# A change to a kernel

A Trainium2 kernel in Tile for eight cores. Each change is traced through the code before it is run; then its result is given, and at the end why.

## The inputs

From the reference program:

~~~python
D_MODEL = 1024
BATCH = 1
SEQ = 512
DEPTH = 2
GRID_W = 64
CTX_LEN = 256
HEAD_DIM = 64
NORM_EPS = 1e-6
ROPE_BASE = 10000.0
POOL_WIDTH = 512
POOL_GROUPS = 4
POOL_WINDOWS = (2, 4, 8, 16)
POOL_GROUP_W = POOL_WIDTH // POOL_GROUPS
NA_HEADS = 8
NA_KH = 8
NA_KW = 16
NA_QC = 16
NA_KC = 32
SWA_HEADS = 8
SWA_KV_HEADS = 2
SWA_WINDOW = 128
SWA_BLOCK = 128
PEER_HEADS = 8
PEER_NKEYS = 128
PEER_EXPERTS = PEER_NKEYS * PEER_NKEYS
PEER_DKEY = 256
PEER_TOPK = 16
PEER_CHUNK = 128
NA_WIDTH = NA_HEADS * HEAD_DIM
SWA_Q_WIDTH = SWA_HEADS * HEAD_DIM
SWA_KV_WIDTH = SWA_KV_HEADS * HEAD_DIM
OFF_KN = 0
OFF_VN = OFF_KN + NA_WIDTH
OFF_KW = OFF_VN + NA_WIDTH
OFF_VW = OFF_KW + SWA_KV_WIDTH
CTX_KV_COLS = OFF_VW + SWA_KV_WIDTH
OFF_QN = CTX_KV_COLS
OFF_QW = OFF_QN + NA_WIDTH
OFF_A = OFF_QW + SWA_Q_WIDTH
OFF_G = OFF_A + POOL_WIDTH
IN_COLS = OFF_G + 3 * D_MODEL
kernel_name = 'hybrid_pool_natten_swa_peer_dit'
_drawn_inputs = setup_float32
def setup_float32(seed: int = 0) -> dict:
    key = jax.random.key(0)
    ks = jax.random.split(key, 24)
    f32 = jnp.float32
    nrm = lambda k, shape, s: jax.random.normal(k, shape, f32) * s
    return {
        'x': nrm(ks[0], (BATCH, SEQ, D_MODEL), 1.0),
        'c': nrm(ks[1], (BATCH, D_MODEL), 1.0),
        'ctx': nrm(ks[2], (BATCH, CTX_LEN, D_MODEL), 1.0),
        'c_ctx': nrm(ks[3], (D_MODEL,), 1.0),
        'ada_w': nrm(ks[4], (DEPTH, D_MODEL, 6 * D_MODEL), D_MODEL ** -0.5),
        'ada_b': nrm(ks[5], (DEPTH, 6 * D_MODEL), 0.02),
        'norm1_g': 1.0 + nrm(ks[6], (DEPTH, D_MODEL), 0.02),
        'norm2_g': 1.0 + nrm(ks[7], (DEPTH, D_MODEL), 0.02),
        'w_in': nrm(ks[8], (DEPTH, D_MODEL, IN_COLS), D_MODEL ** -0.5),
        'pool_w': nrm(ks[9], (DEPTH, POOL_GROUPS, POOL_GROUP_W, POOL_GROUP_W), POOL_GROUP_W ** -0.5),
        'pool_scale': 1.0 + nrm(ks[10], (DEPTH, POOL_WIDTH), 0.1),
        'na_rpb': nrm(ks[11], (DEPTH, NA_HEADS, 2 * NA_KH - 1, 2 * NA_KW - 1), 0.1),
        'swa_sink': nrm(ks[12], (DEPTH, SWA_HEADS), 0.5),
        'w_branch_a': nrm(ks[13], (DEPTH, POOL_WIDTH, D_MODEL), POOL_WIDTH ** -0.5),
        'w_branch_b': nrm(ks[14], (DEPTH, NA_WIDTH, D_MODEL), NA_WIDTH ** -0.5),
        'w_branch_c': nrm(ks[15], (DEPTH, SWA_Q_WIDTH, D_MODEL), SWA_Q_WIDTH ** -0.5),
        'w_out': nrm(ks[16], (DEPTH, D_MODEL, D_MODEL), D_MODEL ** -0.5),
        'peer_wq': nrm(ks[17], (DEPTH, D_MODEL, PEER_HEADS * PEER_DKEY), D_MODEL ** -0.5),
        'peer_keys': nrm(ks[18], (DEPTH, PEER_HEADS, 2, PEER_NKEYS, PEER_DKEY // 2), (PEER_DKEY // 2) ** -0.5),
        'peer_u': nrm(ks[19], (DEPTH, PEER_EXPERTS, D_MODEL), D_MODEL ** -0.5),
        'peer_v': nrm(ks[20], (DEPTH, PEER_EXPERTS, D_MODEL), 0.5),
        'final_g': 1.0 + nrm(ks[21], (D_MODEL,), 0.02),
    }
def setup_float32(seed=0):
    import zlib
    import numpy as np
    out = dict(_drawn_inputs(seed))
    spreads = {}
    factors = {'swa_sink': 8.0, 'final_g': 7.55, 'na_rpb': 2.688}
    for name, (base, spread) in spreads.items():
        noise = np.random.default_rng([zlib.crc32(name.encode()), seed]).standard_normal(out[name].shape)
        drawn = base * np.exp(spread * noise) if base else spread * noise
        out[name] = __import__('jax').numpy.asarray(drawn.astype(out[name].dtype))
    for name, factor in factors.items():
        out[name] = (out[name] * factor).astype(out[name].dtype)
    return out
def setup_inputs():
    return {k: jnp.asarray(v).astype(jnp.bfloat16) for k, v in setup_float32(0).items()}
~~~

## The kernel

This version passes the check below. Parts that the changes do not touch are left out, as marked.

~~~python
import ml_dtypes
import numpy as np
import concourse.bass as bass
from concourse import mybir
from concourse.kernels.custom_comms.mesh import tile_mesh_allgather_device, tile_mesh_alltoall_device
RG = [list(range(8))]
ALL = ("core_a", "core_b", "hbm")
A = mybir.AluOpType
AF = mybir.ActivationFunctionType
X = mybir.AxisListType.X
BF = mybir.dt.bfloat16
F16 = mybir.dt.float16
F32 = mybir.dt.float32
I32 = mybir.dt.int32
U16 = mybir.dt.uint16
EPS = 1e-6
NEG = -1e30
def input_shard_spec():
    return {
        "x": (None, ALL, None),
        "ctx": (None, ALL, None),
        "ada_w": (None, None, ALL),
        "ada_b": (None, ALL),
        "na_rpb": (None, ALL, None, None),
        "swa_sink": (None, ALL),
        "peer_wq": (None, None, ALL),
        "peer_keys": (None, ALL, None, None, None),
        "peer_u": (None, ALL, None),
        "peer_v": (None, ALL, None),
    }
def _consts():
    c = {}
    c["ident"] = np.eye(128, dtype=np.float16)
    c["iota"] = np.tile(np.repeat(np.arange(128, dtype=np.float16), 16)[None], (128, 1))
    c["iota16"] = np.tile(np.tile(np.arange(16, dtype=np.float16), 16)[None], (128, 1))
# ... lines 36 to 45 left out
    R = np.zeros((128, 128), np.float16)
    for m in range(64):
        if m % 32 < 16:
            R[64 + m + 16, 64 + m] = -1
        else:
            R[64 + m - 16, 64 + m] = 1
    c["rot"] = R
# ... lines 53 to 55 left out
    B = np.zeros((31, 127), np.float16)
# ... lines 57 to 61 left out
    cc = np.arange(64)[:, None]
    st = np.clip(cc - 8, 0, 48)
    k = np.arange(64)[None]
    c["cmask"] = np.tile(np.where((k >= st) & (k < st + 16), 0.0, NEG).astype(np.float32), (2, 1))
    bands = np.zeros((8, 128, 5, 144), np.float32)
    for r in range(8):
        w = (2, 4, 8, 16)[r // 2]
        for T, blks in ((512, (0, 1, 3)), (256, (0, 1))):
            for bi, b in enumerate(blks):
                slot = bi if T == 512 else 3 + bi
                for pp in range(128):
                    tp = 128 * b + pp
                    for j in range(144):
                        tt = 128 * b - 8 + j
                        if 0 <= tt < T:
                            lo, hi = min(max(tt - w // 2, 0), T), min(max(tt - w // 2 + w, 0), T)
                            v = (1.0 / (hi - lo)) if lo <= tp < hi else 0.0
                            bands[r, pp, slot, j] = v - (1.0 if tp == tt else 0.0)
    c["band"] = bands.astype(np.float16)
    return c
def kernel(tc, ins, outs):
    nc = tc.nc
    out = outs[0]
    V, S, T, G = nc.vector, nc.scalar, nc.tensor, nc.gpsimd
# ... lines 86 to 89 left out
    with es:
        const = es.enter_context(tc.sbuf_pool(name="const", bufs=1))
        wk = es.enter_context(tc.sbuf_pool(name="wk", bufs=1))
        psS = es.enter_context(tc.psum_pool(name="psS", bufs=2))
        psM = es.enter_context(tc.psum_pool(name="psM", bufs=2))
        psT = es.enter_context(tc.psum_pool(name="psT", bufs=2))
        def mmt(shape, dt=F32):
            return psM.tile(shape, dt, name="pm", tag="pm")
        def trt(shape, dt):
            return psT.tile(shape, dt, name="pt", tag="pt")
        evn = [0]
        def evac(o, i):
            evn[0] += 1
            if evn[0] % 2:
                S.copy(o, i)
            else:
                V.tensor_copy(o, i)
        def load(name, shape, dt, src, pool=const):
            t = pool.tile(shape, dt, name=name)
            nc.sync.dma_start(out=t[:], in_=src)
            return t
        SYNC = mybir.DependencyInfo(mybir.DependencyClass.Sync, mybir.DependencyReason.DATA)
        def dma(o, i, after=None):
            d = nc.sync.dma_start(out=o, in_=i)
            if after is not None:
                tc.add_manual_dep(d.ins, after.ins.name, SYNC, reason="load issued behind an exchange")
            return d
        utp = es.enter_context(tc.sbuf_pool(name="utp", bufs=1))
        rows0 = const.tile([28, 128], BF, name="rows0")
        rows1 = const.tile([48, 128], BF, name="rows1")
        dma(rows0[0:8, :], ins["c"][0].rearrange("(k p) -> k p", p=128))
        dma(rows0[8:16, :], ins["c_ctx"].rearrange("(k p) -> k p", p=128))
        dma(rows0[16:28, :], ins["ada_b"].rearrange("l (k p) -> (l k) p", p=128))
        ident = load("ident", [128, 128], F16, cn["ident"][:])
        xn = wk.tile([96, 1024], BF, name="xn")
        dma(xn[0:64, :], ins["x"][0])
        dma(xn[64:96, :], ins["ctx"][0])
        aw = utp.tile([128, 2, 8, 768], BF, name="aw", tag="vt")
        def load_aw(l, after=None):
            for hf in range(2):
                dma(aw[:, l, 4 * hf:4 * hf + 4, :],
                    ins["ada_w"][l, 512 * hf:512 * hf + 512, :].rearrange("(k p) c -> p k c", p=128), after)
        load_aw(0)
        dma(rows1[0:16, :], ins["norm1_g"].rearrange("l (k p) -> (l k) p", p=128))
# ... lines 134 to 137 left out
        def load_wz(l, which, after=None):
            if l not in wzs:
                wzs[l] = utp.tile([128, 8, 832], BF, name="wz", tag="ut")
            t = wzs[l]
            win = ins["w_in"][l]
            grp = (pid // 4) * 64
            mine = pid * 64
            segs = {"qk": ((0, 1280, 64, mine), (64, 1792, 64, mine), (128, 0, 64, mine), (192, 1024, 64, grp)),
                    "va": ((256, 512, 64, mine), (320, 1152, 64, grp), (384, 2304, 64, mine)),
                    "g0": ((448, 2816, 128, pid * 128),), "g1": ((576, 3840, 128, pid * 128),),
                    "g2": ((704, 4864, 128, pid * 128),)}[which]
            for (a, off, w, sc) in segs:
                dma(t[:, :, a:a + w], win[:, bass.ds(sc + off, w)].rearrange("(k p) c -> p k c", p=128), after)
        load_wz(0, "qk")
        rot = load("rot", [128, 128], F16, cn["rot"][:])
        rope = load("rope", [128, 4, 512], F16, cn["rope"][:])
        identb = const.tile([128, 128], BF, name="identb")
        V.tensor_copy(identb[:], ident[:])
        p = trt([128, 28], BF)
        T.transpose(p[:], rows0[:], identb[0:28, 0:28])
        cols0 = const.tile([128, 28], F32, name="cols0")
        V.tensor_copy(cols0[:], p[:])
        th = const.tile([128, 16], F32, name="th")
        S.activation(th[:], cols0[:, 0:16], AF.Tanh, scale=0.5)
        V.tensor_scalar(out=th[:], in0=th[:], scalar1=0.5, scalar2=0.5, op0=A.mult, op1=A.add)
        sil = const.tile([128, 8, 2], F16, name="sil")
# ... lines 164 to 166 left out
        def ada(l):
            pm = mmt([128, 6, 2])
            for b in range(6):
                for k in range(8):
                    T.matmul(pm[:, b, :], lhsT=aw[:, l, k, 128 * b:128 * b + 128], rhs=sil[:, k, :],
                             start=(k == 0), stop=(k == 7))
            ml = const.tile([128, 6, 2], F32, name="ml%d" % l)
            V.tensor_tensor(out=ml[:], in0=pm[:],
                            in1=cols0[:, 16 + 6 * l:22 + 6 * l].unsqueeze(2).to_broadcast([128, 6, 2]), op=A.add)
            ma = const.tile([128, 8, 12], F32, name="ma%d" % l)
            tile_mesh_allgather_device(tc, ma[:], ml[:].rearrange("p a b -> p (a b)"), "R P F -> S P R F", replica_groups=RG)
            modall[l] = ma[:].rearrange("p r (b v) -> p (r b) v", v=2)
        xT = const.tile([128, 8, 96], F32, name="xT")
        for hf in range(2):
            p = trt([128, 4, 96], BF)
            for k in range(4):
                T.transpose(p[:, k, :], xn[:, 128 * (4 * hf + k):128 * (4 * hf + k) + 128], identb[0:96, 0:96])
            V.tensor_copy(xT[:, 4 * hf:4 * hf + 4, :], p[:])
        ada(0)
        p = trt([128, 48], BF)
        T.transpose(p[:], rows1[:], identb[0:48, 0:48])
        cols1 = const.tile([128, 48], F32, name="cols1")
        V.tensor_copy(cols1[:], p[:])
        onesr = const.tile([1, 128], BF, name="onesr")
        V.memset(onesr[:], 1.0)
        mean = const.tile([128, 128], BF, name="mean")
        V.memset(mean[:], 1.0 / 1024)
        def mods(l):
            m = modall[l]
            r = {}
            for nm, s, g in (("A1", 1, cols1[:, 8 * l:8 * l + 8]), ("A2", 4, cols1[:, 16 + 8 * l:24 + 8 * l])):
                t = wk.tile([128, 8, 2], F32, name=nm, tag=nm)
# ... lines 199 to 201 left out
            t = wk.tile([128, 8, 2], F32, name="G1", tag="G1")
# ... lines 203 to 206 left out
        def rstd(n):
            sq = wk.tile([128, 8, 96], BF, name="sq", tag="sq")
            S.activation(sq[:, 0:5, 0:n], xT[:, 0:5, 0:n], AF.Square)
            V.tensor_tensor(out=sq[:, 5:8, 0:n], in0=xT[:, 5:8, 0:n], in1=xT[:, 5:8, 0:n], op=A.mult)
            pm = mmt([128, 96])
            for k in (5, 6, 7, 0, 1, 2, 3, 4):
                T.matmul(pm[:, 0:n], lhsT=mean[:], rhs=sq[:, k, 0:n], start=(k == 5), stop=(k == 4))
            v = wk.tile([128, 96], F32, name="nv", tag="nv")[:, 0:n]
            y = wk.tile([128, 96], F32, name="ny", tag="ny")[:, 0:n]
            t = wk.tile([128, 96], F32, name="nt", tag="nt")[:, 0:n]
            V.tensor_scalar(out=v, in0=pm[:, 0:n], scalar1=EPS, scalar2=None, op0=A.add)
            V.tensor_scalar(out=t.bitcast(I32), in0=v.bitcast(I32), scalar1=1, scalar2=None, op0=A.logical_shift_right)
            V.tensor_scalar(out=y.bitcast(I32), in0=t.bitcast(I32), scalar1=-1.0, scalar2=float(0x5f3759df), op0=A.mult, op1=A.add)
            for _ in range(2):
                V.tensor_tensor(out=t, in0=y, in1=y, op=A.mult)
                V.scalar_tensor_tensor(out=t, in0=t, scalar=-0.5, in1=v, op0=A.mult, op1=A.mult)
                V.scalar_tensor_tensor(out=y, in0=t, scalar=1.5, in1=y, op0=A.add, op1=A.mult)
            return y
        def norm_mod(n, Am, Bm, o):
            r = rstd(n)
            xa = wk.tile([128, 8, 96], F32, name="xa", tag="xa")
            for (k0, k1) in ((5, 8), (0, 5)):
                V.tensor_tensor(out=xa[:, k0:k1, 0:n], in0=xT[:, k0:k1, 0:n],
                                in1=r.unsqueeze(1).to_broadcast([128, k1 - k0, n]), op=A.mult)
            for k in (5, 0, 6, 1, 7, 2, 3, 4):
                for v, (a, b) in enumerate(((0, 64), (64, n))):
                    if b > a:
                        if k >= 5:
                            S.activation(o[:, k, a:b], xa[:, k, a:b], AF.Identity, scale=Am[:, k, v:v + 1], bias=Bm[:, k, v:v + 1])
                        else:
                            V.tensor_scalar(out=o[:, k, a:b], in0=xa[:, k, a:b], scalar1=Am[:, k, v:v + 1],
                                            scalar2=Bm[:, k, v:v + 1], op0=A.mult, op1=A.add)
        def add_gated(dst, src, g, t0, n, N, w):
            for v, (a, b) in enumerate(((0, 64), (64, N))):
                a, b = max(a, t0), min(b, t0 + n)
                if b > a:
                    tmp = wk.tile([128, 8, 64], F32, name="tmp", tag="tmp", bufs=2)
                    V.tensor_tensor(out=tmp[:, 0:w, 0:b - a], in0=src[:, :, a - t0:b - t0],
                                    in1=g[:, :, v:v + 1].to_broadcast([128, w, b - a]), op=A.mult)
                    V.tensor_tensor(out=dst[:, :, a:b], in0=dst[:, :, a:b], in1=tmp[:, 0:w, 0:b - a], op=A.add)
        wts = {}
        def load_side(l, what, after=None):
            d = wts.setdefault(l, {})
            if what == "br":
                for nm in ("w_branch_a", "w_branch_b", "w_branch_c"):
                    t = wk.tile([128, 4, 128], BF, name=nm, tag=nm)
                    srcw = ins[nm][l, :, bass.ds(pid * 128, 128)]
                    dma(t[:], srcw.rearrange("(g p) c -> p g c", p=128) if nm == "w_branch_a"
                        else srcw.rearrange("(n q) c -> n q c", q=4), after)
                    d[nm] = t
                t = wk.tile([128, 4, 128], BF, name="pw", tag="pw")
                dma(t[:], ins["pool_w"][l].rearrange("g c e -> c g e"), after)
                d["pw"] = t
            elif what == "rp":
                t = wk.tile([15, 31], BF, name="rp", tag="rp")
                dma(t[:], ins["na_rpb"][l, 0], after)
                d["rp"] = t
            else:
                t = wk.tile([128, 8, 256], BF, name="wq", tag="wq")
                dma(t[:], ins["peer_wq"][l].rearrange("(k p) c -> p k c", p=128), after)
                d["wq"] = t
                t = wk.tile([128, 2, 128], BF, name="kn_", tag="kn_")
# ... lines 269 to 271 left out
        for l in range(2):
            last = l == 1
            N = 64 if last else 96
            NT = 8 * N
            with tc.sbuf_pool(name="mix%d" % l, bufs=1) as mx:
                M = mods(l)
                if l == 0:
# ... lines 279 to 281 left out
                    def cload(name, shape, dt, src):
                        t = const.tile(shape, dt, name=name)
                        dma(t[:], src, first)
                        return t
# ... lines 286 to 288 left out
                    sink = const.tile([1, 2], BF, name="sink")
# ... lines 290 to 292 left out
                hT = wk.tile([128, 8, 96], F16, name="hT", tag="hT")
                norm_mod(96, M["A1"], M["B1"], hT)
                hA = wk.tile([128, 8, 8, 96], F16, name="hA", tag="hA")
                tile_mesh_allgather_device(tc, hA[:].rearrange("p r k t -> p r (k t)"), hT[:].rearrange("p k t -> p (k t)"),
                                           "R P F -> S P R F", replica_groups=RG)
                def proj_qk(w):
                    pm = mmt([128, 8, 64])
                    for k in range(8):
                        mi_ = T.matmul(pm[:], lhsT=wa[:, k, 128 * w:128 * w + 128], rhs=hA[:, :, k, 0:64], start=(k == 0), stop=(k == 7))
                        zf.append(mi_)
                    return pm
                zf = []
                def hmain(k):
                    return hA[:, :, k, 0:64]
                def hctx(k):
                    return hA[:, :, k, 64:96]
                QK = mx.tile([128, 2, 768], F16, name="QK")
                for w in range(2):
                    pm = proj_qk(w)
                    raw = mx.tile([128, 512], F16, name="raw", tag="raw", bufs=2)
# ... lines 313 to 315 left out
                    u = mx.tile([128, 512], F16, name="u", tag="u", bufs=2)
# ... lines 317 to 325 left out
                if l == 0:
                    for g in ("g0", "g1", "g2"):
                        load_wz(0, g, z0)
                    band = const.tile([128, 5, 144], F16, name="band")
# ... lines 330 to 333 left out
                def load_un(ch):
                    dma(uns[ch][:], ins["peer_u"][l, 256 * ch:256 * ch + 256, :].rearrange("(e p) d -> p e d", p=128), z0)
                def more_un():
                    ch = len(uns)
                    if ch < 8:
                        uns.append(mx.tile([128, 2, 1024], BF, name="un", tag="un", bufs=6))
                        load_un(ch)
                for _ in range(2):
                    more_un()
                vt_ = mx.tile([128, 6, 3, 64], F16, name="vt_")
                hC = mx.tile([128, 8, 768], F16, name="hC", tag="big")
# ... lines 345 to 353 left out
                gt = mx.tile([128, 3, 8, 96], F16, name="gt")
# ... lines 355 to 364 left out
                wo = mx.tile([128, 8, 1024], BF, name="wo", tag="big")
# ... lines 366 to 370 left out
                if l == 0:
                    load_side(0, "q", z0)
                    iota = const.tile([128, 128, 16], F16, name="iota")
                    dma(iota[:], cn["iota"][:].rearrange("p (j t) -> p j t", t=16), z0)
                    iota16 = const.tile([128, 16, 16], F16, name="iota16")
# ... lines 376 to 378 left out
                rpT = mx.tile([31, 15], BF, name="rpT")
                V.tensor_copy(rpT[:], p[:])
                Tt = mx.tile([128, 14, 64], BF, name="Tt")
# ... lines 382 to 394 left out
                NQ = 512 if last else 768
                obs = [mx.tile([64, 768], F16, name="ob%d" % b) for b in range(3)]
                def softmax(sp, lo, hi, P):
                    nm = mx.tile([128, 1], F32, name="nm", tag="nm", bufs=4)
                    z = mx.tile([128, 1], F32, name="z", tag="z", bufs=4)
                    V.tensor_reduce(out=nm[:], in_=sp[:, lo:hi], axis=X, op=A.max, negate=True)
                    S.activation(P[:, lo:hi], sp[:, lo:hi], AF.Exp, bias=nm[:], accum_out=z[:])
                    V.reciprocal(z[:], z[:])
                    V.tensor_scalar(out=P[:, lo:hi], in0=P[:, lo:hi], scalar1=z[:], scalar2=None, op0=A.mult)
                def attend(br, qi, keys):
                    r0 = 64 * br
                    q0 = 128 * qi
                    sp = psS.tile([128, 1024], F32, name="sp", tag="sp")
                    P = mx.tile([128, 772], F16, name="P", tag="P", bufs=2)
                    return r0, q0, sp, P
                def qk(sp, r0, q0, a, k0, n, stop):
                    T.matmul(sp[:, a:a + n], lhsT=QK[r0:r0 + 64, 0, q0:q0 + 128], rhs=QK[r0:r0 + 64, 1, k0:k0 + n],
                             start=True, stop=stop)
                def pv_(br, P, q0, blocks):
                    nb = len(blocks)
                    pt = trt([128, 6, 128], F16)
                    for i, (a, kt) in enumerate(blocks):
                        T.transpose(pt[:, i, :], P[:, a:a + 128], ident[:])
                    PT = mx.tile([128, 6, 128], F16, name="PT", tag="PT", bufs=2)
                    evac(PT[:, 0:nb, :], pt[:, 0:nb, :])
                    po = mmt([64, 128])
                    for i, (a, kt) in enumerate(blocks):
                        T.matmul(po[:], lhsT=vt_[:, kt, br, :], rhs=PT[:, i, :], start=(i == 0), stop=(i == nb - 1))
                    evac(obs[br][:, q0:q0 + 128], po[:])
                for (nb, t0, slot, q0) in ((4, 0, (0, 1, 1, 2), 0),) + (() if last else ((2, 4, (3, 4), 512),)):
                    pp = mmt([64, 512])
                    for b in range(nb):
                        o = 128 * b
# ... lines 428 to 432 left out
                        for i, (sb_, j0, j1, c0, c1) in enumerate(mm):
                            T.matmul(pp[:, c0:c1], lhsT=vt_[:, t0 + sb_, 2, :], rhs=band[:, slot[sb_], j0:j1],
                                     start=(i == 0), stop=(i == len(mm) - 1))
                    evac(obs[2][:, q0:q0 + 128 * nb], pp[:, 0:128 * nb])
                ogs = {}
                def gather_branch(br):
                    ogb = mx.tile([128, 4, 768], F16, name="og%d" % br)
                    obc = obs[br]
                    if NQ < 768:
                        G.memset(obc[:, NQ:768], 0.0)
                    tile_mesh_allgather_device(tc, ogb[:], obc[:].rearrange_multi_partition("(q p) c -> q p c", p=16),
                                               "R q p c -> S (R p) q c", replica_groups=RG)
                    ogs[br] = ogb
                gather_branch(2)
                for qi in range(4 if last else 6):
                    for br in range(2):
                        if l == 0 and qi == 1 and br == 0:
                            ada(1)
                        r0, q0, sp, P = attend(br, qi, None)
                        if qi < 4 and br == 0:
                            qk(sp, r0, q0, 0, 0, 512, False)
                            T.matmul(sp[:, 0:512], lhsT=identb[:],
                                     rhs=Tt[:, 6 - 2 * qi:14 - 2 * qi, :].rearrange("p a b -> p (a b)"), start=False, stop=True)
                            qk(sp, r0, q0, 512, 512, 256, True)
                            softmax(sp, 0, 768, P)
                            pv_(br, P, q0, [(128 * i, i) for i in range(6)])
                        elif qi < 4:
                            k0, k1 = max(0, qi - 1), min(3, qi + 1)
                            n = 128 * (k1 - k0 + 1)
                            a = 512 - n
                            m0 = 128 * (k0 - qi + 1)
                            qk(sp, r0, q0, a, 128 * k0, n, False)
                            T.matmul(sp[:, a:512], lhsT=identb[:], rhs=swm[:, m0:m0 + n], start=False, stop=True)
                            qk(sp, r0, q0, 512, 512, 256, True)
                            T.matmul(sp[:, 768:769], lhsT=onesr[:], rhs=sink[:, l:l + 1], start=True, stop=True)
                            softmax(sp, a, 769, P)
                            pv_(br, P, q0, [(a + 128 * i, k0 + i) for i in range(k1 - k0 + 1)] + [(512, 4), (640, 5)])
                        else:
                            qk(sp, r0, q0, 512, 512, 256, True)
                            hi = 768
                            if br == 1:
# ... lines 474 to 479 left out
                pwT = mx.tile([128, 4, 128], BF, name="pwT")
                p = trt([128, 4, 128], BF)
                for g in range(4):
                    T.transpose(p[:, g, :], wts[l]["pw"][:, g, :], identb[:])
                evac(pwT[:], p[:])
                sa = mx.tile([128, 4, 128], F16, name="sa")
                for g in range(4):
                    V.tensor_scalar(out=sa[:, g, :], in0=wts[l]["w_branch_a"][:, g, :], scalar1=cols1[:, 32 + 4 * l + g:33 + 4 * l + g],
                                    scalar2=None, op0=A.mult)
                cw = mx.tile([128, 4, 128], F16, name="cw")
                p = mmt([128, 4, 128])
                for g in range(4):
                    for q in range(4):
                        T.matmul(p[32 * g:32 * g + 32, q, :], lhsT=pwT[:, g, q::4], rhs=sa[:, g, :], start=True, stop=True,
                                 tile_position=(0, 32 * g))
                evac(cw[:], p[:])
                ut = utp.tile([128, 8, 16, 128], BF, name="ut", tag="ut")
                def ut_step(ch):
                    for e in range(2):
                        p = trt([128, 8, 128], BF)
                        for k in range(8):
                            T.transpose(p[:, k, :], uns[ch][:, e, 128 * k:128 * k + 128], identb[:])
                        evac(ut[:, :, 2 * ch + e, :], p[:])
                    more_un()
                for ch in range(3):
                    ut_step(ch)
                mT = mx.tile([128, 8, 96], F16, name="mT")
                for b, (wt, og_) in enumerate(((cw, ogs[2]), (wts[l]["w_branch_b"], ogs[0]), (wts[l]["w_branch_c"], ogs[1]))):
                    for (q0, nq, a, e) in ((0, 512, 0, 64),) + (() if last else ((512, 256, 64, 96),)):
                        pm = mmt([128, 512])
                        for q in range(4):
                            T.matmul(pm[:, 0:nq], lhsT=wt[:, q, :], rhs=og_[:, q, q0:q0 + nq], start=(q == 0), stop=(q == 3))
                        pmv = pm[:, 0:nq].rearrange("p (r t) -> p r t", r=8)
                        if b == 0:
                            V.scalar_tensor_tensor(out=mT[:, :, a:e], in0=gt[:, b, :, a:e], scalar=1.0, in1=pmv, op0=A.add, op1=A.mult)
                        else:
                            V.scalar_tensor_tensor(out=gt[:, b, :, a:e], in0=gt[:, b, :, a:e], scalar=1.0, in1=pmv, op0=A.add, op1=A.mult)
                            V.tensor_tensor(out=mT[:, :, a:e], in0=mT[:, :, a:e], in1=gt[:, b, :, a:e], op=A.add)
                mA = mx.tile([128, 8, 96], F16, name="mA")
                if last:
                    V.memset(mT[:, :, 64:96], 0.0)
                tile_mesh_alltoall_device(tc, mA[:], mT[:], replica_groups=RG)
                for ch in range(3, 6):
                    ut_step(ch)
                for hf in range(2):
                    pm = mmt([128, 4, 128])
                    for b in range(4):
                        for k in range(8):
                            T.matmul(pm[:, b, 0:N], lhsT=wo[:, k, 512 * hf + 128 * b:512 * hf + 128 * b + 128], rhs=mA[:, k, 0:N],
                                     start=(k == 0), stop=(k == 7))
                    add_gated(xT[:, 4 * hf:4 * hf + 4, :], pm, M["G1"][:, 4 * hf:4 * hf + 4, :], 0, N, N, 4)
                hT = wk.tile([128, 8, 96], F16, name="hT", tag="hT")
                norm_mod(N, M["A2"], M["B2"], hT)
                if last:
                    V.memset(hT[:, :, 64:96], 0.0)
                hA = wk.tile([128, 8, 8, 96], F16, name="hA", tag="hA")
                tile_mesh_allgather_device(tc, hA[:].rearrange("p r k t -> p r (k t)"), hT[:].rearrange("p k t -> p (k t)"),
                                           "R P F -> S P R F", replica_groups=RG)
                for ch in range(6, 8):
                    ut_step(ch)
            with tc.sbuf_pool(name="peer%d" % l, bufs=1) as pe:
                NCH = N // 16
                wq, kn_ = wts[l]["wq"], wts[l]["kn"]
                kT = pe.tile([128, 2, 128], BF, name="kT")
                p = trt([128, 2, 128], BF)
                for a in range(2):
                    T.transpose(p[:, a, :], kn_[:, a, :], identb[:])
                V.tensor_copy(kT[:], p[:])
                NH = 1 if last else 2
                RH = 8 // NH
                qT = pe.tile([128, 2, NCH, 8, 16], F16, name="qT")
                q0i = None
                for a in range(2):
                    for hf in range(NH):
                        pm = mmt([128, RH, N])
                        for k in range(8):
                            mi_ = T.matmul(pm[:], lhsT=wq[:, k, 128 * a:128 * a + 128], rhs=hA[:, RH * hf:RH * hf + RH, k, 0:N],
                                           start=(k == 0), stop=(k == 7))
                            q0i = q0i or mi_
                        evac(qT[:, a, :, RH * hf:RH * hf + RH, :].rearrange("p c r t -> p r c t"),
                             pm[:].rearrange("p r (c t) -> p r c t", t=16))
                vt = utp.tile([128, 16, 1024], BF, name="vt", tag="vt")
# ... lines 562 to 564 left out
                m8 = pe.tile([128, NCH, 2, 16], F32, name="m8")
                mi = pe.tile([128, NCH, 2, 16], U16, name="mi")
                mf = pe.tile([128, NCH, 2, 16], F16, name="mf")
                b8 = pe.tile([128, NCH, 16], F32, name="b8")
                ge = pe.tile([128, NCH, 16], F32, name="ge")
                bi = pe.tile([128, NCH, 16], U16, name="bi")
                bj = pe.tile([128, NCH, 2, 16], U16, name="bj")
                bf_ = pe.tile([128, NCH, 2, 16], F16, name="bf_")
                pk = pe.tile([128, NCH, 3, 16], F16, name="pk")
                zz = pe.tile([128, NCH], F32, name="zz")
                gl = pe.tile([128, 16, 8, N], F16, name="gl")
                rAs, o2s, wrs, sds = {}, {}, {}, {}
                def r1(c):
                    ps = mmt([128, 2, 128])
                    for a in range(2):
                        T.matmul(ps[:, a, :], lhsT=qT[:, a, c].rearrange("p r t -> p (r t)"), rhs=kT[:, a, :], start=True, stop=True)
                    sc = pe.tile([128, 2, 128], F32, name="sc", tag="sc", bufs=2)
                    S.copy(sc[:], ps[:])
                    s2 = pe.tile([128, 2, 128], F32, name="s2", tag="s2", bufs=1)
                    for a in range(2):
                        V.max(m8[:, c, a, 0:8], sc[:, a, :])
                        V.max_index(mi[:, c, a, 0:8], m8[:, c, a, 0:8], sc[:, a, :])
                        V.match_replace(out=s2[:, a, :], in_to_replace=m8[:, c, a, 0:8], in_values=sc[:, a, :], imm_value=-3e38)
                        V.max(m8[:, c, a, 8:16], s2[:, a, :])
                        V.max_index(mi[:, c, a, 8:16], m8[:, c, a, 8:16], s2[:, a, :])
                    cd = pe.tile([128, 16, 16], F32, name="cd", tag="cd", bufs=1)
                    V.tensor_tensor(out=cd[:], in0=m8[:, c, 0, :].unsqueeze(2).to_broadcast([128, 16, 16]),
                                    in1=m8[:, c, 1, :].unsqueeze(1).to_broadcast([128, 16, 16]), op=A.add)
                    cdf = cd[:].rearrange("p a b -> p (a b)")
                    c2 = pe.tile([128, 256], F32, name="c2", tag="c2", bufs=1)
                    V.max(b8[:, c, 0:8], cdf)
                    V.match_replace(out=c2[:], in_to_replace=b8[:, c, 0:8], in_values=cdf, imm_value=-3e38)
                    V.max(b8[:, c, 8:16], c2[:])
                    V.tensor_tensor(out=ge[:, c, :], in0=b8[:, c, :], in1=b8[:, c, 0:1].to_broadcast([128, 16]), op=A.subtract)
                    V.max_index(bi[:, c, 0:8], b8[:, c, 0:8], cdf)
                    V.max_index(bi[:, c, 8:16], b8[:, c, 8:16], c2[:])
                def r2(c):
                    S.activation(ge[:, c, :], ge[:, c, :], AF.Tanh, scale=0.5)
                    V.tensor_copy(mf[:, c], mi[:, c])
                    V.tensor_scalar(out=bj[:, c, 0, :], in0=bi[:, c, :], scalar1=4, scalar2=None, op0=A.logical_shift_right)
                    V.tensor_scalar(out=bj[:, c, 1, :], in0=bi[:, c, :], scalar1=15, scalar2=None, op0=A.bitwise_and)
                    V.tensor_copy(bf_[:, c], bj[:, c])
                    for a in range(2):
                        oh = pe.tile([128, 16, 16], F16, name="oh", tag="oh", bufs=2)
                        V.tensor_tensor(out=oh[:], in0=iota16[:], in1=bf_[:, c, a, :].unsqueeze(2).to_broadcast([128, 16, 16]), op=A.is_equal)
                        V.tensor_tensor(out=oh[:], in0=oh[:], in1=mf[:, c, a, :].unsqueeze(1).to_broadcast([128, 16, 16]), op=A.mult)
                        with nc.allow_low_precision(reason="one nonzero term per sum: exact"):
                            V.tensor_reduce(out=pk[:, c, a, :], in_=oh[:], axis=X, op=A.add)
                    g = ge[:, c, :]
                    V.tensor_scalar(out=g, in0=g, scalar1=-1.0, scalar2=1.0, op0=A.mult, op1=A.add)
                    V.reciprocal(g, g)
                    V.tensor_scalar(out=g, in0=g, scalar1=2.0, scalar2=-1.0, op0=A.mult, op1=A.add)
                    V.tensor_reduce(out=zz[:, c:c + 1], in_=g, axis=X, op=A.add)
                    V.reciprocal(zz[:, c:c + 1], zz[:, c:c + 1])
                    V.tensor_scalar(out=pk[:, c, 2, :], in0=g, scalar1=zz[:, c:c + 1], scalar2=None, op0=A.mult)
                    p = trt([16, 3, 128], F16)
                    for a in range(3):
                        T.transpose(p[:, a, :], pk[:, c, a, :], ident[:])
                    rt = pe.tile([16, 8, 3, 16], F16, name="rt", tag="rt", bufs=2)
                    S.copy(rt[:].rearrange("p s a t -> p a s t"), p[:].rearrange("p a (s t) -> p a s t", t=16))
                    rA = pe.tile([128, 3, 16], F16, name="rA", tag="rA", bufs=3)
                    tile_mesh_alltoall_device(tc, rA[:].rearrange("p a t -> p (a t)"), rt[:].rearrange("p s a t -> p s (a t)"),
                                              "R p S f -> S (R p) f", replica_groups=RG)
                    rAs[c] = rA
                def o(c):
                    o2 = pe.tile([128, 2, 128, 16], F16, name="o2", tag="o2", bufs=2)
                    def bc(a):
                        return rAs[c][:, a, :].unsqueeze(1).to_broadcast([128, 128, 16])
                    V.tensor_tensor(out=o2[:, 1], in0=iota[:], in1=bc(0), op=A.is_equal)
                    V.tensor_tensor(out=o2[:, 1], in0=o2[:, 1], in1=bc(2), op=A.mult)
                    V.tensor_tensor(out=o2[:, 0], in0=iota[:], in1=bc(1), op=A.is_equal)
                    o2s[c] = o2
                def w(c):
                    o2 = o2s[c]
                    ws = pe.tile([128, 8, 16, 16], F16, name="ws", tag="ws", bufs=2)
                    for t4 in range(4):
                        p = mmt([128, 4, 128])
                        for t in range(4):
                            T.matmul(p[:, t, :], lhsT=o2[:, 0, :, 4 * t4 + t], rhs=o2[:, 1, :, 4 * t4 + t], start=True, stop=True)
                        evac(ws[:].rearrange("p s i t -> p (s i) t")[:, :, 4 * t4:4 * t4 + 4], p[:].rearrange("p t i -> p i t"))
                    wr = pe.tile([128, 8, 16, 16], F16, name="wr", tag="wr", bufs=4)
                    tile_mesh_alltoall_device(tc, wr[:].rearrange("p r i t -> p r (i t)"), ws[:].rearrange("p s i t -> p s (i t)"), replica_groups=RG)
                    wrs[c] = wr
                def u(e):
                    pm = psS.tile([128, 2, 512], F32, name="sp", tag="sp")
                    for hf in range(NH):
                        for k in range(8):
                            T.matmul(pm[:, hf, 0:RH * N].rearrange("p (r t) -> p r t", r=RH), lhsT=ut[:, k, e, :],
                                     rhs=hA[:, RH * hf:RH * hf + RH, k, 0:N], start=(k == 0), stop=(k == 7))
                    S.activation(gl[:, e, :, :].rearrange("p (h r) t -> p h (r t)", h=NH), pm[:, 0:NH, 0:RH * N], AF.Gelu)
                def g(c):
                    t0 = 16 * c
                    V.tensor_tensor(out=wrs[c][:], in0=wrs[c][:], in1=gl[:, :, :, t0:t0 + 16].rearrange("p e r t -> p r e t"), op=A.mult)
                vf = {}
                def v(c):
                    t0 = 16 * (c % 2)
                    if c % 2 == 0:
                        sds[c // 2] = pe.tile([128, 8, 8, 32], F16, name="sd", tag="sd", bufs=2)
                    sd = sds[c // 2]
                    pm = psS.tile([128, 8, 128], F32, name="sp", tag="sp")
                    for hf in range(2):
                        for d in range(4 * hf, 4 * hf + 4):
                            for e in range(16):
                                m_ = T.matmul(pm[:, d, :].rearrange("p (r t) -> p r t", r=8), lhsT=vt[:, e, 128 * d:128 * d + 128],
                                              rhs=wrs[c][:, :, e, :], start=(e == 0), stop=(e == 15))
                                vf.setdefault(c, m_)
                        evac(sd[:, :, 4 * hf:4 * hf + 4, t0:t0 + 16].rearrange("p s d t -> p d s t"),
                             pm[:, 4 * hf:4 * hf + 4, :].rearrange("p d (s t) -> p d s t", t=16))
                def x(q):
                    rd = pe.tile([128, 8, 8, 32], F16, name="rd", tag="rd", bufs=1)
                    tile_mesh_alltoall_device(tc, rd[:].rearrange("p r d t -> p r (d t)"), sds[q][:].rearrange("p s d t -> p s (d t)"), replica_groups=RG)
                    pm = mmt([128, 8, 32])
                    for r in range(8):
                        T.matmul(pm[:], lhsT=ident[:], rhs=rd[:, r], start=(r == 0), stop=(r == 7))
                    add_gated(xT, pm, M["G2"], 32 * q, 32, N, 8)
                def n1(c):
                    f = vf[c]
                    if c == 0:
                        load_wz(1, "qk", f)
                        load_side(1, "rp", f)
                    elif c == 1:
                        load_wz(1, "va", f)
                        load_side(1, "br", f)
                    elif c == 2:
                        load_side(1, "q", f)
                        load_wz(1, "g0", f)
                    elif c == 3:
                        load_wz(1, "g1", f)
                        load_wz(1, "g2", f)
                fn = {"r": r1, "s": r2, "o": o, "w": w, "u": u, "g": g, "v": v, "x": x, "n": n1}
                order = ("r0 u0 u1 s0 r1 u2 u3 s1 u4 u5 o0 r2 u6 u7 w0 s2 u8 u9 o1 r3 u10 w1 s3 u11 u12 o2 r4 u13 u14 w2 u15 "
                         "g0 s4 v0 n0 g1 o3 r5 s5 w3 v1 n1 g2 x0 o4 v2 n2 w4 g3 v3 n3 x1 o5 w5 g4 v4 g5 v5 x2") if not last else (
                         "r0 u0 u1 s0 r1 u2 u3 u4 s1 u5 o0 r2 u6 u7 u8 s2 w0 u9 u10 o1 r3 u11 u12 s3 w1 u13 u14 u15 o2 "
                         "g0 v0 w2 g1 o3 v1 x0 w3 g2 v2 g3 v3 x1")
                for st in order.split():
                    fn[st[0]](int(st[1:]))
        with tc.sbuf_pool(name="fin", bufs=1) as fp:
            r = rstd(64)
            xa = fp.tile([128, 8, 64], F32, name="xa2")
            V.tensor_tensor(out=xa[:], in0=xT[:, :, 0:64], in1=cols1[:, 40:48].unsqueeze(2).to_broadcast([128, 8, 64]), op=A.mult)
            yT = fp.tile([128, 8, 64], BF, name="yT")
            V.tensor_tensor(out=yT[:], in0=xa[:], in1=r.unsqueeze(1).to_broadcast([128, 8, 64]), op=A.mult)
            yn = fp.tile([64, 1024], BF, name="yn")
            p = trt([64, 8, 128], BF)
            for k in range(8):
                T.transpose(p[:, k, :], yT[:, k, :], identb[:])
            evac(yn[:], p[:].rearrange("p a b -> p (a b)"))
            yA = fp.tile([64, 8, 1024], BF, name="yA")
            tile_mesh_allgather_device(tc, yA[:], yn[:], "R P F -> S P R F", replica_groups=RG)
            nc.sync.dma_start(out=out[0].rearrange("(r t) d -> t r d", r=8), in_=yA[:])
~~~

## The check

Each version is built for the chip and then run in the instruction-level simulator with its race detector on. The run must end, and the outputs must be finite and agree with the reference within bounds. A version can fail by a data race, a semaphore race, a deadlock, NaN or inf, wrong values, a read of memory that it has not written, or a refusal by the build. The simulator fills memory that was never written with NaN and refuses most reads of bytes that still belong to an earlier tile. Tile gives a tile its slot at its first write; tiles of one tag take their slots in the order in which the code first writes them, while other ready work may be reordered; a deadlock over slots is found when the kernel is built.

## Change 1, to the kernel above

~~~diff
--- before.py
+++ after.py
@@ -14,6 +14,8 @@
 I32 = mybir.dt.int32
 U16 = mybir.dt.uint16
 EPS = 1e-6
+ET = mybir.EngineType
+MANUAL = {ET.PE, ET.Activation, ET.DVE, ET.Pool}
 NEG = -1e30
 def input_shard_spec():
     return {
@@ -121,7 +123,7 @@
         dma(rows0[8:16, :], ins["c_ctx"].rearrange("(k p) -> k p", p=128))
         dma(rows0[16:28, :], ins["ada_b"].rearrange("l (k p) -> (l k) p", p=128))
         ident = load("ident", [128, 128], F16, cn["ident"][:])
-        xn = wk.tile([96, 1024], BF, name="xn")
+        xn = wk.tile([96, 1024], BF, name="xn", tag="hA")
         dma(xn[0:64, :], ins["x"][0])
         dma(xn[64:96, :], ins["ctx"][0])
         aw = utp.tile([128, 2, 8, 768], BF, name="aw", tag="vt")
@@ -574,12 +576,15 @@
                 zz = pe.tile([128, NCH], F32, name="zz")
                 gl = pe.tile([128, 16, 8, N], F16, name="gl")
                 rAs, o2s, wrs, sds = {}, {}, {}, {}
-                def r1(c):
+                scs = {}
+                def k0(c):
                     ps = mmt([128, 2, 128])
                     for a in range(2):
                         T.matmul(ps[:, a, :], lhsT=qT[:, a, c].rearrange("p r t -> p (r t)"), rhs=kT[:, a, :], start=True, stop=True)
-                    sc = pe.tile([128, 2, 128], F32, name="sc", tag="sc", bufs=2)
-                    S.copy(sc[:], ps[:])
+                    scs[c] = pe.tile([128, 2, 128], F32, name="sc", tag="sc", bufs=4)
+                    S.copy(scs[c][:], ps[:])
+                def r1(c):
+                    sc = scs[c]
                     s2 = pe.tile([128, 2, 128], F32, name="s2", tag="s2", bufs=1)
                     for a in range(2):
                         V.max(m8[:, c, a, 0:8], sc[:, a, :])
@@ -598,8 +603,9 @@
                     V.tensor_tensor(out=ge[:, c, :], in0=b8[:, c, :], in1=b8[:, c, 0:1].to_broadcast([128, 16]), op=A.subtract)
                     V.max_index(bi[:, c, 0:8], b8[:, c, 0:8], cdf)
                     V.max_index(bi[:, c, 8:16], b8[:, c, 8:16], c2[:])
+                def t(c):
+                    S.activation(ge[:, c, :], ge[:, c, :], AF.Tanh, scale=0.5)
                 def r2(c):
-                    S.activation(ge[:, c, :], ge[:, c, :], AF.Tanh, scale=0.5)
                     V.tensor_copy(mf[:, c], mi[:, c])
                     V.tensor_scalar(out=bj[:, c, 0, :], in0=bi[:, c, :], scalar1=4, scalar2=None, op0=A.logical_shift_right)
                     V.tensor_scalar(out=bj[:, c, 1, :], in0=bi[:, c, :], scalar1=15, scalar2=None, op0=A.bitwise_and)
@@ -617,6 +623,7 @@
                     V.tensor_reduce(out=zz[:, c:c + 1], in_=g, axis=X, op=A.add)
                     V.reciprocal(zz[:, c:c + 1], zz[:, c:c + 1])
                     V.tensor_scalar(out=pk[:, c, 2, :], in0=g, scalar1=zz[:, c:c + 1], scalar2=None, op0=A.mult)
+                def r3(c):
                     p = trt([16, 3, 128], F16)
                     for a in range(3):
                         T.transpose(p[:, a, :], pk[:, c, a, :], ident[:])
@@ -638,10 +645,10 @@
                     o2 = o2s[c]
                     ws = pe.tile([128, 8, 16, 16], F16, name="ws", tag="ws", bufs=2)
                     for t4 in range(4):
-                        p = mmt([128, 4, 128])
+                        p = mmt([128, 4, 128]) if t4 < 2 else trt([128, 4, 128], F32)
                         for t in range(4):
                             T.matmul(p[:, t, :], lhsT=o2[:, 0, :, 4 * t4 + t], rhs=o2[:, 1, :, 4 * t4 + t], start=True, stop=True)
-                        evac(ws[:].rearrange("p s i t -> p (s i) t")[:, :, 4 * t4:4 * t4 + 4], p[:].rearrange("p t i -> p i t"))
+                        S.copy(ws[:].rearrange("p s i t -> p (s i) t")[:, :, 4 * t4:4 * t4 + 4], p[:].rearrange("p t i -> p i t"))
                     wr = pe.tile([128, 8, 16, 16], F16, name="wr", tag="wr", bufs=4)
                     tile_mesh_alltoall_device(tc, wr[:].rearrange("p r i t -> p r (i t)"), ws[:].rearrange("p s i t -> p s (i t)"), replica_groups=RG)
                     wrs[c] = wr
@@ -668,7 +675,7 @@
                                 m_ = T.matmul(pm[:, d, :].rearrange("p (r t) -> p r t", r=8), lhsT=vt[:, e, 128 * d:128 * d + 128],
                                               rhs=wrs[c][:, :, e, :], start=(e == 0), stop=(e == 15))
                                 vf.setdefault(c, m_)
-                        evac(sd[:, :, 4 * hf:4 * hf + 4, t0:t0 + 16].rearrange("p s d t -> p d s t"),
+                        S.copy(sd[:, :, 4 * hf:4 * hf + 4, t0:t0 + 16].rearrange("p s d t -> p d s t"),
                              pm[:, 4 * hf:4 * hf + 4, :].rearrange("p d (s t) -> p d s t", t=16))
                 def x(q):
                     rd = pe.tile([128, 8, 8, 32], F16, name="rd", tag="rd", bufs=1)
@@ -691,13 +698,15 @@
                     elif c == 3:
                         load_wz(1, "g1", f)
                         load_wz(1, "g2", f)
-                fn = {"r": r1, "s": r2, "o": o, "w": w, "u": u, "g": g, "v": v, "x": x, "n": n1}
-                order = ("r0 u0 u1 s0 r1 u2 u3 s1 u4 u5 o0 r2 u6 u7 w0 s2 u8 u9 o1 r3 u10 w1 s3 u11 u12 o2 r4 u13 u14 w2 u15 "
-                         "g0 s4 v0 n0 g1 o3 r5 s5 w3 v1 n1 g2 x0 o4 v2 n2 w4 g3 v3 n3 x1 o5 w5 g4 v4 g5 v5 x2") if not last else (
-                         "r0 u0 u1 s0 r1 u2 u3 u4 s1 u5 o0 r2 u6 u7 u8 s2 w0 u9 u10 o1 r3 u11 u12 s3 w1 u13 u14 u15 o2 "
-                         "g0 v0 w2 g1 o3 v1 x0 w3 g2 v2 g3 v3 x1")
-                for st in order.split():
-                    fn[st[0]](int(st[1:]))
+                fn = {"k": k0, "r": r1, "t": t, "s": r2, "T": r3, "o": o, "w": w, "u": u, "g": g, "v": v, "x": x, "n": n1}
+                order = ("k0 k1 u0 k2 k3 r0 u1 k4 t0 s0 r1 u2 T0 t1 s1 r2 u3 k5 u4 T1 t2 o0 s2 r3 u5 u6 w0 u7 T2 t3 o1 s3 r4 "
+                         "u8 u9 w1 u10 T3 t4 o2 s4 r5 u11 u12 w2 u13 T4 t5 s5 u14 u15 T5 o3 g0 w3 v0 n0 g1 o4 w4 v1 n1 "
+                         "g2 o5 w5 v2 n2 g3 x0 v3 n3 g4 v4 x1 g5 v5 x2") if not last else (
+                         "k0 k1 u0 k2 k3 r0 u1 t0 s0 r1 u2 u3 T0 u4 t1 s1 r2 u5 u6 T1 u7 t2 o0 s2 r3 u8 u9 w0 u10 T2 u11 u12 "
+                         "t3 s3 u13 T3 o1 u14 u15 w1 g0 v0 o2 g1 w2 v1 o3 w3 g2 v2 g3 x0 v3 x1")
+                with tc.manual_schedule(engines=MANUAL):
+                    for st in order.split():
+                        fn[st[0]](int(st[1:]))
         with tc.sbuf_pool(name="fin", bufs=1) as fp:
             r = rstd(64)
             xa = fp.tile([128, 8, 64], F32, name="xa2")
~~~

### Trace

1. Hunks in diff order.
 - `ET` and `MANUAL` name four engines: PE, Activation, DVE and Pool.
 - `xn` takes tag `hA` in `wk` (bufs=1).
 - `r1` is split. `k0` does the score matmuls and `S.copy` into `scs[c]`, tag `sc`, bufs 2 to 4; `r1` reads `scs[c]`.
 - The Tanh on `ge` moves from `r2` to `t`.
 - The transposes, `rt`, `rA` and the exchange move to `r3` (key `T`).
 - `w` takes its PSUM tiles half from `pm` and half from `pt`, and evacuates by `S.copy`.
 - `v` evacuates by `S.copy`.
 - New `order` strings run inside `tc.manual_schedule(engines=MANUAL)`.

2. New Python names. `k0` is also an integer in the attention loop: `k0, k1 = max(0, qi - 1), min(3, qi + 1)`. Does the function survive until `fn` is built? In each layer the attention loop precedes `def k0(c)`, and `fn` takes the value after that. `norm_mod` and `qk` hold their own local `k0`. The name `t` is local in `w` (`for t in range(4)`), and local in `load` and `rstd`. `T` is only a string key, so `T.matmul` still means the tensor engine. No name is misbound in the printed lines.

3. `xn` in the `hA` slot. `xn` needs 1024*2 = 2048 bytes and `hA` needs 8*8*96*2 = 12288, so the slot is 12288 bytes. `xn` is first written by the opening DMAs. Its printed readers are the eight transposes filling `xT`. The first `hA` write is the allgather of `norm_mod(96, ...)`, which depends on `xT` through `rstd`, so the readers precede it locally. Could a faster peer write this core's `hA` early? The second gather into `hA` of each layer likewise reuses a slot that local matmuls have read, and the language allows for ready signals that peers await. The ready signal therefore gates the peers, and the previous tile's readers belong to the release that it waits for. The exchange's internals are not printed, but nothing printed exposes the new slot to more than the old reuse did.

4. Space. `wk` loses 2048 bytes; `pe` gains two `sc` buffers of 2*128*4 = 1024 bytes each, so 2048. During the peer phase the net change is zero, and during `mix` it is a fall.

5. PSUM in `w`. `trt([128, 4, 128], F32)` is 4*128*4 = 2048 bytes, one bank, the same as `[128, 8, 128]` BF. The pools remain psS 2*4096, psM 2*2048, psT 2*2048 = 16384 bytes, the whole partition. Each matmul there has `start=True, stop=True` on its own 128 columns; clearing the bank's bits harms nothing because no sum stays open, as the Trainium skill's PSUM page describes for closed groups. ScalarE reads PSUM and writes SBUF in fp16, which is legal. The bank shared with `r3`'s F16 transposes passes through a tile release.

6. Under manual order each engine executes in listed order, so the danger is a tile whose first write comes before the last reader of the slot's earlier owner. Layer 0, tag `sc` (4 slots): k0 k1 k2 k3 fill four; `k4` reuses slot 0, whose readers are in `r0`, and the string has `k3 r0 u1 k4`. `k5` needs `r1`; `r1 u2 T0 t1 s1 r2 u3 k5` has it first. `r4` and `r5` follow their `k`. Layer 1 has NCH = 4 and makes only four tiles.

7. Tag `rA` (3 slots): `T3` needs `o0`, which stands right after `T1 t2`. `T4` needs `o1`, which stands after `T2 t3`. `T5` needs `o2`, which stands before `w2` and `T4`. Layer 1: `T3` needs `o0`, which is earlier. Every reuse finds its reader behind it.

8. Tag `o2` (2 slots): o2 needs w0, o3 needs w1, o4 needs w2, o5 needs w3. The tail `T5 o3 g0 w3 v0 n0 g1 o4 w4 v1 n1 g2 o5 w5` satisfies the last ones, and `w2` precedes `T4`. Layer 1 runs `o0 ... w0 ... o1 ... w1 ... o2 ... w2 ... o3 w3`. `ws` and `rt` are read only by the exchange issued in the same step.

9. Tag `wr` (4 slots): `w4` needs `v0`, and `w3 v0 n0 g1 o4 w4` supplies it. `w5` needs `v1`, which is in front. Tag `sd` (2 slots): `v4` needs `x0`; `g3 x0 v3 n3 g4 v4` has it. Is `x1` after both writers of `sds[1]`? They are `v2` and `v3`, both earlier; `x2` follows `v4` and `v5`. Layer 1: `x0` after `v1`, `x1` after `v3`. `s2`, `cd`, `c2`, `oh`, `rd`, `sp`, `pm` and `pt` open and end within one step.

10. Data order, first, middle and last chunk of layer 0. Chunk 0: k0, r0, t0, s0, T0, o0, w0, g0, v0. Chunk 3: k3, r3, t3, s3, T3, o3, w3, g3, v3. Chunk 5: k5, r5, t5, s5, T5, o5, w5, g5, v5. Every producer stands first, so `pk`, `ge`, `rAs`, `wrs` and `vf` exist when used. `t(c)` reads `ge` after `r(c)` wrote it and before `s(c)` reads it. `u0` to `u15` all precede `g0`, so `gl` is whole. In layer 1, u0 to u15 also all precede `g0`, and chunk 3 runs k3, r3, t3, s3, T3, o3, w3, g3, v3.

11. Exchanges between cores. Could Pool in fixed order wait on a peer that waits back? All cores run one program in one order; the n-th exchange needs the peers' readiness and their data for that exchange, which by steps 6 to 10 depend on earlier steps. By induction there is no cycle. SP is not in `MANUAL`; its prefetches (`n0` to `n3`) depend on `vf[c]`, an earlier matmul, and `wz` takes the `ut` slot after `u15`, already behind.

12. Semaphores: manual order fixes sequence, and Tile still derives the waits from the access history. ScalarE gains the copies in `w` and `v`; the matmuls that read `ws` results do so only through exchanges, and `x` reads `sd` through its exchange. No printed wait is removed.

13. Weighing up: no fault follows from the steps. The riskiest access is the first gather into `hA` over `xn`, closed by `hA`'s dependence on `xT` and the tile's release. Next is `w4` into the slot of `wr` 0, closed by `v0` standing before `w4`. The remaining doubt is how the builder's manual scheduling treats the exchanges' internal instructions, which the printed lines do not show. The forecast is a pass.

Verdict before the run: it passes the check (chance of passing: 80 in 100).

### Result

The version passed the check.

## Why change 1 passed

A near version deadlocked:

~~~text
concourse.bass_interp.DeadlockException: Deadlock detected!
Tile sc_1591 (needed by I-1592, InstTensorCopy from kernel.py::585) is waiting for a slot of tag 'sc' (without tag= or offset=, a tile's tag is its name) of pool 'peer0' (bufs=4); all of that tag's slots are held by sc_1515, sc_1538, sc_1543, sc_1586.
If the tiles on a line above must be live at the same time, raise bufs= for their tag or give some of them another tag.
Core 0, ins I-1593, InstActivation from kernel.py::607 deadlocked waiting for instruction I-1592, InstTensorCopy from kernel.py::585 to start in instruction I-1593
[cut]
~~~

From that version to this one:

~~~diff
--- before.py
+++ after.py
@@ -700,5 +700,5 @@
                         load_wz(1, "g2", f)
                 fn = {"k": k0, "r": r1, "t": t, "s": r2, "T": r3, "o": o, "w": w, "u": u, "g": g, "v": v, "x": x, "n": n1}
-                order = ("k0 k1 u0 k2 k3 r0 u1 k4 k5 t0 s0 r1 u2 T0 t1 s1 r2 u3 u4 T1 t2 o0 s2 r3 u5 u6 w0 u7 T2 t3 o1 s3 r4 "
+                order = ("k0 k1 u0 k2 k3 r0 u1 k4 t0 s0 r1 u2 T0 t1 s1 r2 u3 k5 u4 T1 t2 o0 s2 r3 u5 u6 w0 u7 T2 t3 o1 s3 r4 "
                          "u8 u9 w1 u10 T3 t4 o2 s4 r5 u11 u12 w2 u13 T4 t5 s5 u14 u15 T5 o3 g0 w3 v0 n0 g1 o4 w4 v1 n1 "
                          "g2 o5 w5 v2 n2 g3 x0 v3 n3 g4 v4 x1 g5 v5 x2") if not last else (
~~~

The place most easily broken is the `sc` ring. Tag `sc` has `bufs=4`, layer 0 makes six such tiles, and `manual_schedule` keeps Activation and DVE in the listed order. `k4` needs the slot freed by `r0`, and `k5` the slot freed by `r1`. The passing string reads `r1 u2 T0 t1 s1 r2 u3 k5`, so the last reader of chunk 1's scores stands before the copy that reuses its slot. Layer 1 has four chunks and never reuses one.

The near version had `k4 k5 t0 s0 r1`. Its message says `sc_1591`, needed by I-1592, waits for a slot while four tiles hold all of them, and that I-1593, an InstActivation, waits for I-1592 to start. Counted from the hunk headers, line 585 is the `S.copy` in `k0(c)` and line 607 the Tanh in `t(c)`. In the near string the first such copy that cannot get its slot is that of `k5`, and the next instruction on Activation is the Tanh of `t0`, so the holders are chunks 1 to 4. `k5` waits for `r1`; `r1` stands behind `s0` on DVE; `s0` reads the `ge` that `t0` writes; `t0` stands behind `k5` on Activation. That closes a cycle. The rule, a slot frees only after its tile's last use and a manual engine does not pass a blocked instruction, comes from the code and the message.

The trace in hindsight. Step 6 decided it: it names the danger as a first write placed before the last reader of the slot's earlier owner, and requires `r1` before `k5`, exactly what the near version lacked. Steps 7 to 9 apply the same test to `rA`, `o2`, `wr` and `sd`, and their placements recount correctly. Steps 3 and 11 rest on the insides of the exchanges, which are not printed. The pass settles in the simulator the doubt of step 13 about exchanges under manual scheduling, and that of step 3 about `xn` in the `hA` slot; neither is settled for a chip (not run).

To carry over. When a kernel's steps are put under a fixed per-engine order, check for each tag with fewer buffers than tiles that, at each write that reuses a slot, every use of at least one tile holding a slot of that tag can finish without that write and without any instruction listed after it on the same engine.
